# A change to a kernel

A Trainium2 kernel in raw Bass. Each change is traced through the code before it is run; then its result is given, and at the end why.

## The inputs

From the reference program:

~~~python
D_MODEL = 1024
BATCH = 1
SEQ = 512
DEPTH = 1
DEC_BATCH = 8
DEC_SEQ = 1
PAST_LEN = 4096
PAGE_SIZE = 128
N_META = 16
MLA_HEADS = 8
Q_LORA = 384
KV_LORA = 256
NOPE_DIM = 64
ROPE_DIM = 32
V_DIM = 64
ROPE_THETA = 10000.0
Q_BLOCK = 128
RET_HEADS = 4
RET_DK = 128
RET_DV = 128
RET_CHUNK = 128
D_FF = 2816
CONV_W = 3
LN_EPS = 1e-5
RMS_EPS = 1e-6
ALPHA = (2 * DEPTH) ** 0.25
BETA = (8 * DEPTH) ** -0.25
IN_SIZES = (Q_LORA, KV_LORA, ROPE_DIM, RET_HEADS * RET_DK, RET_HEADS * RET_DK, RET_HEADS * RET_DV, RET_HEADS * RET_DV, D_MODEL, D_MODEL)
N_IN = Q_LORA + KV_LORA + ROPE_DIM + 2 * RET_HEADS * RET_DK + 2 * RET_HEADS * RET_DV + 2 * D_MODEL
kernel_name = 'mla_retention_convffn_hybrid_step'
~~~

The reference program's inputs, by name, type and shape:

~~~text
x_prompt: float32 [1, 512, 1024]
x_sample: float32 [8, 1, 1024]
cache_kv_latent: float32 [1, 320, 128, 256]
cache_k_rope: float32 [1, 320, 128, 32]
state_retention: float32 [1, 8, 4, 128, 128]
state_ffn_conv: float32 [1, 8, 2, 2816]
page_table: int32 [8, 32]
meta_tokens: float32 [16, 1024]
ln0_g: float32 [1024]
ln0_b: float32 [1024]
w_in: float32 [1, 1024, 4768]
q_norm_g: float32 [1, 384]
kv_norm_g: float32 [1, 256]
w_uq: float32 [1, 384, 8, 96]
w_uk: float32 [1, 256, 8, 64]
w_uv: float32 [1, 256, 8, 64]
ret_gn_g: float32 [1, 512]
w_attn_out: float32 [1, 512, 1024]
w_ret_out: float32 [1, 512, 1024]
w_o: float32 [1, 1024, 1024]
ln1_g: float32 [1, 1024]
ln1_b: float32 [1, 1024]
w_ffn_in: float32 [1, 1024, 5632]
conv_w: float32 [1, 3, 2816]
conv_b: float32 [1, 2816]
w_ffn_out: float32 [1, 2816, 1024]
ln2_g: float32 [1, 1024]
ln2_b: float32 [1, 1024]
~~~

## The kernel

This version passes the check below. Parts that the changes do not touch are left out, as marked.

~~~python
from contextlib import ExitStack, contextmanager
import numpy as np
import concourse.bass as bass
from concourse import mybir
ALU = mybir.AluOpType
ACT = mybir.ActivationFunctionType
F32 = mybir.dt.float32
F32R = mybir.dt.float32r
I32 = mybir.dt.int32
AX = mybir.AxisListType.X
P = 128
D = 1024
KT = D // P
SEQ, META, DEC = 512, 16, 8
COLS = DEC + META + SEQ
HALF = COLS // 2
T0 = DEC + META
NT = 5
HEADS, NOPE, ROPE, VD = 8, 64, 32, 64
QD_ = NOPE + ROPE
QL, KVL = 384, 256
RH, RD = 4, 128
DFF = 2816
FT = DFF // P
PAGE, NPAGES = 128, 32
PAST = PAGE * NPAGES
NCH = 8
# ... lines 28 to 31 left out
OFF_Q, OFF_C, OFF_KR, OFF_RQ = 0, 384, 640, 672
OFF_RK, OFF_RV, OFF_RG = 1184, 1696, 2208
OFF_GA, OFF_GB = 2720, 3744
# ... lines 35 to 38 left out
def shape_constants():
# ... lines 40 to 64 left out
    sq[:, 0] = np.eye(P)
    sq[:, 1] = 1.0
    sq[:, 2] = 1.0 / P
# ... lines 68 to 74 stand in the diff
    m[:, 24] = i % 4
    m[:, 25] = 8 * (i % 4)
    for g in range(4):
        for j in range(HEADS):
            m[32 * g + j, 26 + HEADS * g + j] = 1.0
        for h in range(HEADS):
# ... lines 81 to 86 stand in the diff
    def __init__(self, sem, step=1, start=0):
        self.sem, self.step, self.n, self.term, self.inside = sem, step, start, 0, False
    def add(self, k=1):
        assert not k or not Count.looping or self.inside, f"not declared in the loop: {self.sem}"
        self.n += k
    def after(self, k=1):
        self.add(k)
        assert self.n > 0, f"a wait against zero: {self.sem}"
        return self.term + self.n * self.step
    looping = False
@contextmanager
def loop(eng, count, per):
    with eng.Fori(0, count) as i:
        begun = {}
        for c, k in per.items():
            begun[c], c.term, c.inside = c.n, i * (k * c.step), True
        Count.looping = True
        yield i
        Count.looping = False
        bad = {str(c.sem): (c.n - begun[c], k) for c, k in per.items() if c.n - begun[c] != k}
        assert not bad, f"counts per iteration differ (found, declared): {bad}"
    for c, k in per.items():
        c.n += (count - 1) * k
        c.term, c.inside = 0, False
def build(nc, ins, outs):
    ctx = ExitStack()
    with ctx:
# ... lines 114 to 120 left out
        def fixed(name, shape, dt=F32):
            n = int(np.prod(shape[1:])) * 4
            t = nc.alloc_sbuf_tensor_at(name, shape, dt, offset=base + top[0])
            top[0] += -(-n // 32) * 32
            return t
        XH = fixed("x_hi", [P, KT, COLS], F32R)
        XL = fixed("x_lo", [P, KT, COLS], F32R)
        RAW = fixed("w_raw", [P, 2, 8, SLOT_W])
        WH = fixed("w_hi", [P, 2, 8, SLOT_W], F32R)
        WL = fixed("w_lo", [P, 2, 8, SLOT_W], F32R)
        ab_off = top[0]
        AT = fixed("attn_T", [P, 4, COLS])
# ... lines 133 to 139 stand in the diff
        CSP = fixed("conv_last_T", [P, FT, 2])
        CSS = fixed("conv_new_T", [P, 2, FT, 4])
        QS = fixed("q_sample", [P, HEADS, DEC])
        EPS = fixed("eps", [P, 2])
# ... lines 144 to 148 left out
        PTI = fixed("page_table_rows", [P, DEC], I32)
        IDX = fixed("page_rows", [P, DEC, NCH + 1], I32)
        CN8 = fixed("latent_new_T", [P, 2, DEC])
        KR8 = fixed("rope_new_T", [P, DEC])
# ... lines 153 to 158 left out
        def plan(start, *items):
            got, off = [], start
            for name, shape, *dt in items:
                got.append(at(name, off, shape, *dt))
                off += -(-int(np.prod(shape[1:])) * 4 // 32) * 32
            return got, off
        IDENT, ONES, MEAN, CENTRE, CAUSAL = (SQ[:, j, :] for j in range(5))
        (XK,), e0 = plan(0, ("x_tok", [P, NT, D]))
        e0 = max(e0, 32768)
        (VR, CN, LN0), _ = plan(e0 + 21760, ("vec_rows", [P, 2, P]), ("conv_rows", [16, 2, 1408]), ("ln0_T", [P, 2 * KT]))
        (RR, HC, RQ, RK, RV, RG, SW, TP, RQD, KDEC, VTOK, KTOK0, VBLK, INT, IN0, RS, ST, OT, OC, OSQ,
         ORS), e1 = plan(
            e0, ("ret_rope", [P, 2, COLS]), ("ret_head", [P, RH, 2 * P + T0 + 8]), ("rq", [P, COLS]),
            ("rk", [P, COLS]), ("rv", [P, COLS]), ("rg", [P, COLS]), ("rot_swap", [P, COLS]),
            ("rot_tmp", [P, COLS]), ("rq_dec", [P, 4, P]), ("k_dec", [P, NT, P]), ("v_tok", [P, NT, P]),
            ("k_tok0", [P, P]), ("v_blocks", [P, DEC, P], F32R), ("inner", [P, 4, P]), ("inner0", [P, T0]),
            ("states", [P, NT, P]), ("state_s", [P, DEC, P]), ("o_T", [P, COLS]), ("o_cent", [P, COLS]),
# ... lines 176 to 188 stand in the diff
        assert PGC.shape[2] * KVL * 4 == 32768
        (PGR, SCB, PB, QRB, SSM, OL, SPART, OPART, QNW, QRW, RTT), e4 = plan(
            65536, ("pages_r", [P, 2, NPAGES, ROPE]),
# ... lines 192 to 224 left out
        PS = ctx.enter_context(nc.psum_tensor("PS", [P, 8, 512], F32))
        def pair(p, lo=0, hi=P):
            return PS[lo:hi, 2 * p:2 * p + 2, 0:HALF]
        def two(ap):
            return ap.rearrange("p (a b) -> p a b", a=2)
        def head_space(hh, lo, n, rows=P):
# ... lines 231 to 235 left out
        s_free = [sem(f"psum_free{p}") for p in range(4)]
        s_fa = [sem(f"psum_full_for_act{p}") for p in range(4)]
        s_fd = [sem(f"psum_full_for_dve{p}") for p in range(4)]
        s_act, s_dve, s_pool = sem("act_own_order"), sem("dve_own_order"), sem("pool_own_order")
        s_win = [sem(f"weights_landed{j}") for j in range(2)]
        s_whi, s_wsplit, s_done = sem("weights_hi"), sem("weights_split"), sem("slot_done")
# ... lines 242 to 262 left out
        S = sems
        w_in = ins["w_in"][0].rearrange("(k p) n -> p k n", p=P)
# ... lines 265 to 269 left out
        w_uq = ins["w_uq"][0].rearrange("(k p) h n -> p k h n", p=P)
        w_uk = ins["w_uk"][0].rearrange("(k p) h n -> p k (h n)", p=P)
        w_uv = ins["w_uv"][0].rearrange("(k p) h n -> p k (h n)", p=P)
        N_RET = 0
        N_LAT = N_RET + 2 * RH
        N_GATE = N_LAT + 3
# ... lines 276 to 290 left out
        def evac_cols(t):
            c0, r = tile_cols(t)
            return slice(c0, c0 + r), r
# ... lines 294 to 297 left out
        def _(sp):
            raw_free = Count(S["weights_split"])
            state_stored, sn, inner = Count(S["state_stored"], 16), Count(S["sn_ready"]), Count(S["inner_ready"])
            final_stored = Count(S["final_state_stored"], 16)
            out_stored = Count(S["out_stored"], 16)
# ... lines 303 to 307 left out
            def cols_slot(n, w, c0, c1, nk=8, k0=0, first=False):
                par = buf(n)
                slot(par, [(RAW[:, par, 0:nk, 0:P], w[:, k0:k0 + nk, bass.ds(c0, P)]),
                           (RAW[:, par, 0:nk, P:2 * P], w[:, k0:k0 + nk, bass.ds(c1, P)])], first)
# ... lines 312 to 333 left out
            def state_store(h):
                sp.wait_ge(inner.sem, inner.after())
                sp.dma_start(outs[4][0, 0, bass.ds(h, 1)].rearrange("h k v -> k (h v)"), RS[:, NT - 1, :]
                             ).then_inc(S["final_state_stored"], 16)
                sp.wait_ge(sn.sem, sn.after())
                sp.dma_start(sto_dram[:, :, bass.ds(h, 1), :].rearrange("k b h v -> k b (h v)"), ST[:]
                             ).then_inc(S["state_stored"], 16)
                sp.wait_ge(state_stored.sem, state_stored.after())
            state_load(0)
            sp.wait_ge(S["x_feat"], 5)
            sp.dma_start(xT_scr, XS[:]).then_inc(S["x_tok_stored"], 16)
# ... lines 345 to 351 left out
            cols_slot(N_LAT, w_in, OFF_Q, OFF_Q + P)
            par = (N_LAT + 1) % 2
            slot(par, [(RAW[:, par, :, 0:P], w_in[:, :, OFF_Q + 2 * P:OFF_Q + 3 * P]),
# ... lines 355 to 368 stand in the diff
                    src = w_uq[:, :, bass.ds(p * 2 + hh, 1), :].rearrange("p k h n -> p k (h n)")
                    sp.dma_start(UQ[:, :, hh, 0:QD_], src[:, :, 0:QD_]).then_inc(hw, 16)
                    sp.dma_start(UQ[:, :, hh, QD_:QD_ + 16], src[:, :, QD_ - 16:QD_]).then_inc(hw, 16)
# ... lines 372 to 384 stand in the diff
            store(outs[3][0, 0, 0:META, :], KRO[DEC:T0, 0, :])
# ... lines 386 to 396 stand in the diff
            cols_slot(N_MERGE + 2, w_ao, 0, P, 4)
            cols_slot(N_MERGE + 3, w_ao, 2 * P, 3 * P, 4)
            for j in range(2):
# ... lines 400 to 457 left out
        def _(pool):
# ... lines 459 to 466 left out
                ).then_inc(page_sem(b, c), 16)
            def rope_page(b):
                nc.gpsimd.indirect_dma_start(
# ... lines 470 to 481 stand in the diff
                chunk(1, c)
            def pace(b, c):
                if c >= 2:
# ... lines 485 to 514 left out
        def _(act):
            chain = Count(S["act_own_order"])
            landed = [Count(s_win[j], 16) for j in range(2)]
            reuse = Count(s_done)
            done = Count(s_done)
            fa = [Count(s_fa[p]) for p in range(4)]
            def hi(n, nk=8, first=False):
                par = buf(n)
                act.wait_ge(landed[par].sem, landed[par].after(2))
                if not first:
                    act.wait_ge(reuse.sem, reuse.after())
                nc.scalar.activation(WH[:, par, 0:nk], RAW[:, par, 0:nk], ACT.Copy).then_inc(s_whi, 1)
# ... lines 527 to 544 left out
            def feat(ks, t0, t1):
                cols = slice(tile_cols(t0)[0], sum(tile_cols(t1)))
                for k in ks:
                    src = PS[:, 4 + k // 2, 256 * (k % 2):256 * (k % 2) + 256] if t0 else PS[:, 2, T0 * k:T0 * (k + 1)]
                    last = nc.scalar.activation(XS[:, k, cols], src, ACT.Identity, scale=LN0[:, k:k + 1],
                                                bias=LN0[:, KT + k:KT + k + 1])
# ... lines 551 to 575 left out
            k_feat, q_feat, head_done = Count(S["k_feat"]), Count(S["q_feat"]), Count(S["head_done"])
            def swap(scale):
                for lo in (0, 64):
                    ins_ = nc.scalar.activation(two(SW[lo:lo + 64, :]), pair(0, 64 - lo, 128 - lo), ACT.Copy,
                                                scale=scale)
                ins_.then_inc(S["swap_ready"], 1)
            def centred():
                act.wait_ge(fa[2].sem, fa[2].after())
                nc.scalar.activation(two(OC[:]), pair(2), ACT.Copy)
                nc.scalar.activation(two(OSQ[:]), pair(2), ACT.Square).then_inc(S["sq_ready"], 1)
            def deviation():
                act.wait_ge(fa[3].sem, fa[3].after())
                nc.scalar.activation(two(ORS[:]), pair(3), ACT.Sqrt, bias=EPS[:, 0:1]).then_inc(S["sd_ready"], 1)
            sample_rows = Count(S["sample_rows"])
            def sample_rows_back():
                act.wait_ge(sample_rows.sem, sample_rows.after())
                nc.scalar.activation(SOUT[:], PS[:, 6, 0:P], ACT.Copy).then_inc(S["rows_back"], 1)
            def ret_head(prev, n_next):
# ... lines 594 to 601 left out
                act.wait_ge(done.sem, done.after())
                nc.scalar.activation(two(RV[:]), pair(1), ACT.Copy).then_inc(s_free[1], 1)
# ... lines 604 to 606 left out
                act.wait_ge(fa[0].sem, fa[0].after())
# ... lines 608 to 610 left out
                act.wait_ge(done.sem, done.after())
                if prev:
                    act.wait_ge(head_done.sem, head_done.after())
                nc.scalar.activation(two(RG[:]), pair(1), ACT.Silu).then_inc(S["g_ready"], 1)
            ret_head(False, 2)
# ... lines 616 to 655 stand in the diff
            act.sem_inc(S["gate_stored0"], 16)
            act.sem_inc(S["gate_stored1"], 16)
            def gate(g, p):
                s, m, half = g // 4, (g // 2) % 2, g % 2
                if g % 4 == 3:
                    act.wait_ge(done.sem, done.after())
                else:
                    act.wait_ge(gate_full.sem, gate_full.after())
                if g % 4 == 0:
                    act.wait_ge(stored[s].sem, stored[s].after())
                ins_ = nc.scalar.activation(SG[:, s, m, half * HALF:(half + 1) * HALF], PS[:, half, 0:HALF],
                                            ACT.Tanh, scale=0.5)
                ins_.then_inc(S[f"gate_free{half}"], 1)
# ... lines 669 to 672 left out
            def exps(s):
# ... lines 674 to 676 left out
                at_ = 16 * hh
                nc.scalar.activation(EX[0:r, hh, 0:w], head_space(hh, 0, w, r), ACT.Exp, bias=SMX[0:r, at_:at_ + 1],
                                     accum_out=SMX[0:r, at_ + 4:at_ + 5]).then_inc(S["exp_ready"], 1)
            def probs_back(s):
                t, hh = divmod(s, 2)
                act.wait_ge(probs_turned.sem, probs_turned.after())
# ... lines 683 to 686 left out
                nc.scalar.activation(PTS[0:META, hh, 0, 0:r], head_space(hh, 0, r, META), ACT.Copy
                                     ).then_inc(S["probs_back"], 1)
            def hi_quarter(n, q):
                par, k = buf(n), slice(2 * q, 2 * q + 2)
                if q == 0:
                    act.wait_ge(landed[par].sem, landed[par].after(2))
                    act.wait_ge(reuse.sem, reuse.after())
                last = nc.scalar.activation(WH[:, par, k], RAW[:, par, k], ACT.Copy)
# ... lines 695 to 703 stand in the diff
                gate(2, p)
                for s in range(2 * NT):
                    probs_back(s)
                    if s % 2:
                        gate(3 + s // 2, p)
                    if s and s + 1 < 2 * NT:
# ... lines 710 to 718 stand in the diff
                act.wait_ge(ct.sem, ct.after())
                nc.scalar.activation(CT[:, c].rearrange("p a b -> p (a b)"),
                                     PS[:, 0:2, :].rearrange("p a b -> p (a b)"), ACT.Copy
                                     ).then_inc(S["ct_act"], 1)
            def exp_sample(par):
                act.wait_ge(shifted.sem, shifted.after())
                nc.scalar.activation(PB[:, par, 0:33], SCB[:, par], ACT.Exp, scale=SCALE).then_inc(S["exp_s"], 1)
            def parts_back(a):
                act.wait_ge(scored.sem, scored.after(2))
                nc.scalar.activation(SPART[:, a, :], PS[:, 4 + a, 0:P], ACT.Copy).then_inc(S["parts_back"], 1)
# ... lines 729 to 875 left out
        def _(dve):
# ... lines 877 to 881 left out
            def lo(n, nk=8):
                par = buf(n)
                dve.wait_ge(whi.sem, whi.after())
                V.tensor_tensor(WL[:, par, 0:nk], RAW[:, par, 0:nk], WH[:, par, 0:nk].bitcast(F32), ALU.subtract
                                ).then_inc(s_wsplit, 1)
# ... lines 887 to 1025 left out
                ins_.then_inc(S["inner_ready"], 1)
            V.memset(QBL[:], 0.0)
            ret_head(0, False)
# ... lines 1029 to 1045 stand in the diff
            hd = Count(S["head_done"])
            dve.wait_ge(hd.sem, hd.after(RH))
            R0, R1 = slice(64, 96), slice(96, 128)
            def rotated(p, j):
                dve.wait_ge(chain.sem, chain.after(0))
                V.tensor_tensor(two(TQ[R0, 0, :]), pair(p, 96, 128), two(MR[R1, :]), ALU.mult)
                V.tensor_tensor(two(TQ[R0, 1, :]), pair(p, 64, 96), two(MR[R0, :]), ALU.mult).then_inc(chain.sem, 1)
                dve.wait_ge(chain.sem, chain.after())
            rotated(1, 0)
            for j in range(2):
                V.tensor_tensor(KTB[R0, j, :], TQ[R0, 0, :], TQ[R0, 1, :], ALU.add).then_inc(chain.sem, 1)
                chain.add()
# ... lines 1058 to 1064 stand in the diff
            dve.wait_ge(chain.sem, chain.after())
# ... lines 1066 to 1092 stand in the diff
                t, hh = divmod(s, 2)
                dve.wait_ge(scores.sem, scores.after())
                r, w = tile_cols(t)[1], score_width(t)
# ... lines 1096 to 1104 left out
            def normalise(s):
# ... lines 1106 to 1108 left out
                at_ = 16 * hh
# ... lines 1110 to 1113 left out
            def attn_pair(p):
# ... lines 1115 to 1129 left out
                V.tensor_copy(UKT[0:64].rearrange("p a b c -> p (a b c)"), PS[0:64, 6, :]).then_inc(S["uk_T_ready"], 1)
# ... lines 1131 to 1135 left out
                last.then_inc(s_free[3], 1)
# ... lines 1137 to 1140 left out
                for s in range(2, 2 * NT):
                    maxima(s)
                    normalise(s)
                    if s >= 6:
                        lo_quarter(N_GATE, s - 6)
                dve.wait_ge(fd[1].sem, fd[1].after())
# ... lines 1147 to 1155 stand in the diff
            lat_turned = Count(S["lat_turned"])
            def stage_query(b):
                par = b % 2
# ... lines 1159 to 1230 left out
            attn_done = Count(S["attn_done"], start=1)
# ... lines 1232 to 1485 left out
        def _(pe):
# ... lines 1487 to 1489 left out
            def tile(par, m, nk, xh, xl, k0, p, done=None, start=True, stop=True, halves=(0, 1), ks=None):
                for k in ks or range(nk):
                    for w, xs in ((WH, (xh, xl)), (WL, (xh,))):
                        for j, x in enumerate(xs):
                            for half in halves:
                                bank = 2 * p + half
                                last = T.matmul(PS[:, bank, 0:HALF], w[:, par, k, m * P:(m + 1) * P],
                                                x[:, k0 + k, half * HALF:(half + 1) * HALF],
                                                start=start and k == 0 and w is WH and j == 0,
                                                stop=stop and k == nk - 1 and w is WL)
                if done is not None:
                    last.then_inc(done, 1)
            def small(p, lhs, rhs, done):
                for half in range(2):
                    for i, (a, b) in enumerate(zip(lhs, rhs)):
                        last = T.matmul(PS[:, 2 * p + half, 0:HALF], a, b[:, half * HALF:(half + 1) * HALF],
                                        start=i == 0, stop=i == len(lhs) - 1)
                last.then_inc(done, 1)
# ... lines 1508 to 1552 left out
            def outputs():
                pe.wait_ge(inner.sem, inner.after())
                for t in range(1, NT):
                    out = PS[:, 6, P * (t - 1):P * t]
                    T.matmul(out, VTOK[:, t, :], INT[:, t - 1, :], start=True, stop=False)
                    T.matmul(out, RS[:, t - 1, :], RQD[:, t - 1, :], start=False, stop=True)
                T.matmul(PS[:, 7, 0:T0], VTOK[0:T0, 0, :], IN0[0:T0, :], start=True, stop=True).then_inc(s_fd[3], 1)
                for j in range(2):
                    last = T.matmul(PS[:, 4 + j, :], KS[0:96, :],
                                    VBLK[0:96, 4 * j:4 * j + 4, :].rearrange("p b v -> p (b v)"), start=True, stop=True)
                last.then_inc(s_fd[2], 1)
            def sample_out():
                pe.wait_ge(sn.sem, sn.after())
                for b in range(DEC):
                    rows_ = slice(32 * (b % 4), 32 * (b % 4) + 32)
                    last = T.matmul(PS[rows_, 6, 0:P], QBL[:, b, :], ST[:, b, :], start=b < 4, stop=b >= 4,
                                    skip_group_check=True)
                last.then_inc(S["sample_rows"], 1)
            rows_back = Count(S["rows_back"])
            def sample_sum():
                pe.wait_ge(rows_back.sem, rows_back.after())
                T.matmul(PS[:, 7, 32:32 + DEC], SOUT[:], SMALL[:, 58:58 + DEC], start=True, stop=True).then_inc(s_fd[3], 1)
            def centre():
                pe.wait_ge(ot.sem, ot.after())
                small(2, [CENTRE], [OT], s_fa[2])
            def variance():
                pe.wait_ge(sq.sem, sq.after())
                small(3, [MEAN], [OSQ], s_fa[3])
            def ret_head(prev):
# ... lines 1582 to 1606 left out
                for t in range(1, NT):
                    c, _ = evac_cols(t)
# ... lines 1609 to 1619 left out
                last.then_inc(s_fd[3], 1)
# ... lines 1621 to 1623 left out
                for t in range(1, NT):
                    c, _ = evac_cols(t)
                    T.matmul(PS[:, 4, P * (t - 1):P * t], RK[:, c], RQ[:, c], start=True, stop=True)
                    last = T.matmul(PS[:, 5, P * (t - 1):P * t], KDEC[:, t, :], VTOK[:, t, :], start=True, stop=True)
                last.then_inc(s_fd[2], 1)
                T.matmul(PS[0:T0, 6, 0:T0], RK[:, 0:T0], RQ[:, 0:T0], start=True, stop=True)
                T.matmul(PS[:, 6, P:2 * P], KDEC[0:T0, 0, :], VTOK[0:T0, 0, :], start=True, stop=True
                         ).then_inc(s_fd[3], 1)
            ret_head(False)
# ... lines 1633 to 1683 stand in the diff
                    if g % 4 == 0:
                        pe.wait_ge(split.sem, split.after())
                    pe.wait_ge(gate_free[half].sem, gate_free[half].after())
# ... lines 1687 to 1693 left out
                if 7 in k_range:
                    last.then_inc(s_done if g % 4 == 3 else S["gate_full"], 1)
            def scores(s):
# ... lines 1697 to 1706 left out
            def turn_probs(s):
# ... lines 1708 to 1715 left out
                last.then_inc(S["probs_turned"], 1)
            def weigh(t):
                r = tile_cols(t)[1]
                for k in range(t + 1):
                    w = P if k else META
                    for hh in range(2):
                        rows_ = slice(64 * hh, 64 * hh + 64)
                        out = PS[rows_, 2, P * (t - 1):P * t] if t else PS[rows_, 3, 0:T0]
# ... lines 1724 to 1738 stand in the diff
                    c, r = evac_cols(t)
                    if t == 0:
                        c, r = slice(DEC, T0), META
# ... lines 1742 to 1744 left out
                last.then_inc(s_fd[2], 1)
                for hh in range(2):
                    for k in range(2):
# ... lines 1748 to 1754 stand in the diff
                    for hh in range(2):
                        last = T.matmul(PS[:, 6, (2 * k + hh) * DEC:(2 * k + hh + 1) * DEC], UKT[0:NOPE, hh, k, :],
                                        QT[0:NOPE, hh, 0:DEC], start=True, stop=True)
                last.then_inc(s_fd[3], 1)
                gate(2, range(4))
                pe.wait_ge(free[2].sem, free[2].after())
                pe.wait_ge(free[3].sem, free[3].after())
# ... lines 1762 to 1764 left out
                for s in range(2 * NT):
                    turn_probs(s)
                    gate(3 + s // 2, range(4 * (s % 2), 4 * (s % 2) + 4))
                    pe.wait_ge(probs_back.sem, probs_back.after())
                    if s + 2 < 2 * NT:
                        scores(s + 2)
# ... lines 1771 to 1784 stand in the diff
            pe.wait_ge(gate_free[0].sem, gate_free[0].after())
            pe.wait_ge(gate_free[1].sem, gate_free[1].after())
# ... lines 1787 to 2117 left out
def kernel(**inputs):
# ... lines 2119 to 2124 left out
    for name in _INS:
        a = _np.ascontiguousarray(inputs[name])
        arrays[f"in_{name}_dram"] = a
        ins[name] = nc.dram_tensor(f"in_{name}_dram", a.shape, _mybir.dt.from_np(a.dtype), kind="ExternalInput").ap()
# ... lines 2129 to 2133 left out
~~~

## The check

Each version is built for the chip and then run in the instruction-level simulator with its race detector on. The run must end, and the outputs must be finite and agree with the reference within bounds. A version can fail by a data race, a semaphore race, a deadlock, NaN or inf, wrong values, a read of memory that it has not written, or a refusal by the build. The simulator fills memory that was never written with NaN and refuses most reads of bytes that still belong to an earlier tile. The race detector takes semaphore waits and drains, with what follows from them, as order. Queue order serves between TensorE's matmuls and transposes, except in the row-tile case below; on another engine it does not order a compute instruction's write after an earlier compute instruction's read, whatever the distance. It also counts as data races, when nothing orders them, two engines on one PSUM bank and 32-partition quadrant, reads included; two matmuls from different row tiles of one tiling mode into one bank and quadrant; and two Pool instructions in which different Q7 cores both read or both write the same 16 partitions, the cores being counted from each operand's start partition. A wait on an engine's compute instruction covers its earlier compute instructions. Most reads of SBUF or PSUM bytes last written under another tensor's name are refused, padding included.

## Change 1, to the kernel above

~~~diff
--- before.py
+++ after.py
@@ -68,7 +68,7 @@
     sq[:, 3] = np.eye(P) - 1.0 / P
     sq[:, 4] = np.where(i[None, :] <= i[:, None], 0.0, NEG)
     c["square"] = sq
-    m = np.zeros((P, 74), f32)
+    m = np.zeros((P, 82), f32)
     jj = np.arange(META)
     m[DEC:T0, 0:META] = np.where(jj[None, :] <= jj[:, None], 0.0, NEG)
     m[0:DEC, 16:24] = np.where(np.eye(DEC) > 0, 0.0, NEG)
@@ -81,6 +81,7 @@
             m[32 * g + h, 58 + h] = 1.0
             if g < 3:
                 m[32 * g + h, 66 + h] = 1.0
+    m[:, 74:82] = 8 * (i % 4)[:, None] + np.arange(NCH)[None, :]
     c["small"] = m
     return c
 class Count:
@@ -133,7 +134,7 @@
         BT = fixed("ret_T", [P, 4, COLS])
         TT = nc.alloc_sbuf_tensor_at("sum_T", [P, KT, COLS], F32, offset=base + ab_off)
         SQ = fixed("square_consts", [P, 5, P])
-        SMALL = fixed("small_consts", [P, 74])
+        SMALL = fixed("small_consts", [P, 82])
         VT = fixed("vectors_T", [P, 9])
         CV = fixed("conv_T", [P, 88])
         PV = fixed("conv_prev_T", [P, FT, 2 * DEC])
@@ -176,13 +177,17 @@
             ("o_sq", [P, COLS]), ("o_rstd", [P, COLS]))
         (KS, VS, QBL, SOUT), _ = plan(
             101152, ("k_stack", [P, P], F32R), ("v_stack", [P, P], F32R), ("q_diag", [P, DEC, 32]), ("state_rows", [P, P]))
-        (CTOK, QN, CNT, MR, KRT, KRO, UQ, UK, TQ, QT, KTB, VB, UKT, SG), e2 = plan(
-            32768, ("c_tok", [P, NT, KVL]), ("q_lat", [P, 3, COLS]), ("c_lat", [P, 2, COLS]),
-            ("mla_rope", [P, COLS]), ("k_rope_T", [P, COLS]), ("k_rope_tok", [P, NT, ROPE]),
-            ("w_uq", [P, 3, 2, P]), ("w_uk", [P, 2, P]), ("rope_tmp", [P, 2, COLS]), ("q_heads", [P, 2, COLS]),
-            ("k_heads", [P, 2, COLS]), ("v_pair", [P, NT, P]), ("w_uk_T", [P, 2, 2, P]),
+        (QN, CNT, MR, QSQ, RIN, TQ), e2 = plan(
+            0, ("q_lat", [P, 3, COLS]), ("c_lat", [P, 2, COLS]), ("mla_rope", [P, COLS]), ("lat_sq", [P, 3, COLS]),
+            ("lat_rms", [P, COLS]), ("rope_tmp", [P, 2, COLS]))
+        assert e2 <= e0
+        (CTOK, _, KTB, _, KRT, KRO, UQ, UK), e2 = plan(
+            32768, ("c_tok", [P, NT, KVL]), ("gap0", [P, 944]), ("k_heads", [P, 2, COLS]), ("gap1", [P, 128]),
+            ("k_rope_T", [P, COLS]), ("k_rope_tok", [P, NT, ROPE]), ("w_uq", [P, 3, 2, P]), ("w_uk", [P, 2, P]))
+        (QT, _, VB, UKT, SG), e2 = plan(
+            61920, ("q_heads", [P, 2, COLS]), ("gap2", [P, 1072]), ("v_pair", [P, NT, P]), ("w_uk_T", [P, 2, 2, P]),
             ("gate_out", [P, 2, 2, COLS]))
-        (QSQ, RIN), _ = plan(e2, ("lat_sq", [P, 3, COLS]), ("lat_rms", [P, COLS]))
+        assert e2 == e1
         (EX, PTS), e3 = plan(e2, ("probs", [P, 2, 528]), ("probs_T", [P, 2, NT, P]))
         (PGC,), _ = plan(0, ("pages_c", [P, 2, NPAGES, KVL]))
         (CTX, QAB, UV), e3b = plan(e3, ("c_tok0", [T0, KVL]), ("q_abs", [P, 2, DEC, HEADS]), ("w_uv", [P, 2, 512]))
@@ -355,14 +360,11 @@
                        (RAW[:, par, :, P:P + 96], w_in[:, :, OFF_KR - 64:OFF_KR + ROPE])])
             sp.dma_start(RAW[:, par, :, P + 96:P + 112], w_in[:, :, OFF_KR + 16:OFF_KR + 32]).then_inc(S["kr_landed"], 16)
             sp.dma_start(RAW[:, par, :, P + 112:P + 128], w_in[:, :, OFF_KR:OFF_KR + 16]).then_inc(S["kr_landed"], 16)
-            state_store(RH - 1)
-            sp.wait_ge(final_stored.sem, final_stored.after(RH))
-            cols_slot(N_LAT + 2, w_in, OFF_C, OFF_C + P)
-            head_done = Count(S["head_done"])
-            sp.wait_ge(head_done.sem, head_done.after(RH))
             sp.wait_ge(S["x_tok_stored"], 16)
             sp.dma_start(MR[64:P, :], consts["mla_rope"].ap()).then_inc(S["idx_in"], 16)
             sp.dma_start(UV[:], w_uv).then_inc(S["idx_in"], 16)
+            cols_slot(N_LAT + 2, w_in, OFF_C, OFF_C + P)
+            state_store(RH - 1)
             def head_weights(p):
                 hw = S["head_w_landed"]
                 for hh in range(2):
@@ -372,13 +374,18 @@
                     sp.dma_start(UQ[:, :, hh, QD_ + 16:P], src[:, :, NOPE:NOPE + 16]).then_inc(hw, 16)
                 sp.dma_start(UK[:], w_uk[:, :, bass.ds(p * P, P)]).then_inc(hw, 16)
             head_weights(0)
-            tok_out = Count(S["tok_out_ready"])
             def store(dst, src):
                 sp.dma_start(dst, src).then_inc(S["out_stored"], 16)
             proj_done = Count(S["proj_done"])
             cols_slot(N_GATE, w_in, OFF_GA, OFF_GA + P)
             cols_slot(N_GATE + 1, w_in, OFF_GB, OFF_GB + P)
-            sp.wait_ge(tok_out.sem, tok_out.after())
+            with loop(sp, 3, {raw_free: 2, proj_done: 1}) as i:
+                sp.wait_ge(proj_done.sem, proj_done.after())
+                head_weights(i + 1)
+                cols_slot(N_GATE, w_in, i * 2 * P + (OFF_GA + 2 * P), i * 2 * P + (OFF_GA + 3 * P))
+                cols_slot(N_GATE + 1, w_in, i * 2 * P + (OFF_GB + 2 * P), i * 2 * P + (OFF_GB + 3 * P))
+            sp.wait_ge(s_free[3], 6)
+            sp.wait_ge(S["tok_out_ready"], 1)
             store(outs[2][0, 0, 0:META, :], CTX[DEC:T0, :])
             store(outs[2][0, 0, META:, :].rearrange("(t p) c -> p t c", p=P), CTOK[:, 1:NT, :])
             store(outs[6][0, :, 0, :], CTX[0:DEC, :])
@@ -386,11 +393,6 @@
             store(outs[3][0, 0, META:, :].rearrange("(t p) c -> p t c", p=P), KRO[:, 1:NT, :])
             store(outs[7][0, :, 0, :], KRO[0:DEC, 0, :])
             store(outs[9][0, :, 0, :], ins["state_ffn_conv"][0, :, 1, :])
-            with loop(sp, 3, {raw_free: 2, proj_done: 1}) as i:
-                sp.wait_ge(proj_done.sem, proj_done.after())
-                head_weights(i + 1)
-                cols_slot(N_GATE, w_in, i * 2 * P + (OFF_GA + 2 * P), i * 2 * P + (OFF_GA + 3 * P))
-                cols_slot(N_GATE + 1, w_in, i * 2 * P + (OFF_GB + 2 * P), i * 2 * P + (OFF_GB + 3 * P))
             sp.wait_ge(out_stored.sem, out_stored.after(7))
             cols_slot(N_MERGE, w_ro, 0, P, 4)
             cols_slot(N_MERGE + 1, w_ro, 2 * P, 3 * P, 4)
@@ -470,12 +472,13 @@
                     out=PGR[:, b % 2, :, :].rearrange("p r c -> p (r c)"), out_offset=None, in_=rope_rows,
                     in_offset=bass.IndirectOffsetOnAxis(ap=IDX[:, b, NCH:NCH + 1], axis=0)
                 ).then_inc(S[f"rope_pages{b % 2}"], 16)
-            idx = Count(S["idx_ready"])
-            pool.wait_ge(idx.sem, idx.after())
+            pool.wait_ge(S["idx_ready"], 1)
+            pool.wait_ge(S["uk_T_ready"], 4)
             for c in range(NCH):
                 chunk(0, c)
             attn_done = Count(S["attn_done"], start=1)
             pool.wait_ge(attn_done.sem, attn_done.after(4))
+            pool.wait_ge(S["out_stored"], 16 * 7)
             rope_page(0)
             rope_page(1)
             for c in range(2):
@@ -616,40 +619,41 @@
             with loop(act, RH - 1, {landed[0]: 2, landed[1]: 2, reuse: 2, done: 2, fa[0]: 2, fa[2]: 1, fa[3]: 1,
                                     q_feat: 1, k_feat: 1, head_done: 1, sample_rows: 1}):
                 ret_head(True, 2)
-            sample_rows_back()
-            centred()
-            deviation()
             kr = Count(S["kr_landed"], 16)
             act.wait_ge(kr.sem, kr.after(2))
             hi(N_LAT + 1)
-            act.wait_ge(head_done.sem, head_done.after())
-            act.wait_ge(S["x_tok_stored"], 16)
-            act.wait_ge(S["state_stored"], 16 * RH)
-            act.wait_ge(S["final_state_stored"], 16 * RH)
             act.wait_ge(fa[0].sem, fa[0].after())
             nc.scalar.activation(two(QN[:, 0, :]), pair(0), ACT.Copy).then_inc(s_free[0], 1)
+            sample_rows_back()
             act.wait_ge(done.sem, done.after())
             nc.scalar.activation(two(QN[:, 1, :]), pair(1), ACT.Copy).then_inc(s_free[1], 1)
+            hi(N_LAT + 2)
+            centred()
+            act.wait_ge(s_free[0], 2)
+            act.wait_ge(s_free[1], 2 + RH)
+            nc.scalar.activation(QSQ[:, 0:2, :], QN[:, 0:2, :], ACT.Square)
             act.wait_ge(fa[0].sem, fa[0].after())
-            nc.scalar.activation(two(QN[:, 2, :]), pair(0), ACT.Copy).then_inc(chain.sem, 1)
-            chain.add()
-            act.wait_ge(chain.sem, chain.after(0))
-            nc.scalar.activation(QSQ[:], QN[:], ACT.Square).then_inc(S["lat_sq"], 1)
-            hi(N_LAT + 2)
+            nc.scalar.activation(two(QN[:, 2, :]), pair(0), ACT.Copy).then_inc(s_free[0], 1)
+            act.wait_ge(s_free[0], 3)
+            nc.scalar.activation(QSQ[:, 2, :], QN[:, 2, :], ACT.Square).then_inc(S["lat_sq"], 1)
+            deviation()
+            act.wait_ge(done.sem, done.after())
+            hi(N_GATE)
             act.wait_ge(fa[2].sem, fa[2].after())
             nc.scalar.activation(two(RIN[:]), pair(2), ACT.Sqrt, bias=EPS[:, 1:2], scale=1.0 / QL
                                  ).then_inc(S["lat_sd"], 1)
-            act.wait_ge(done.sem, done.after())
             act.wait_ge(fa[0].sem, fa[0].after())
             nc.scalar.activation(two(CNT[:, 0, :]), pair(0), ACT.Copy).then_inc(s_free[0], 1)
             act.wait_ge(done.sem, done.after())
             nc.scalar.activation(two(CNT[:, 1, :]), pair(1), ACT.Copy).then_inc(chain.sem, 1)
+            act.wait_ge(s_free[0], 4)
             act.wait_ge(chain.sem, chain.after())
             nc.scalar.activation(QSQ[:, 0:2, :], CNT[:], ACT.Square).then_inc(S["lat_sq"], 1)
-            hi(N_GATE)
-            act.wait_ge(fa[3].sem, fa[3].after())
-            nc.scalar.activation(two(QSQ[:, 2, :]), pair(3), ACT.Sqrt, bias=EPS[:, 1:2], scale=1.0 / KVL
+            act.wait_ge(fa[1].sem, fa[1].after())
+            nc.scalar.activation(two(QSQ[:, 2, :]), pair(1), ACT.Sqrt, bias=EPS[:, 1:2], scale=1.0 / KVL
                                  ).then_inc(S["lat_sd"], 1)
+            act.wait_ge(head_done.sem, head_done.after())
+            act.wait_ge(S["x_tok_stored"], 16)
             gate_full = Count(S["gate_full"])
             stored = [Count(S[f"gate_stored{j}"], 16) for j in range(2)]
             nmax, probs_turned = Count(S["nmax_ready"]), Count(S["probs_turned"])
@@ -695,9 +699,11 @@
                 if q == 3:
                     last.then_inc(s_whi, 1)
             turn_free = Count(S["gate_free1"], start=1)
-            def gate_pair(p):
+            def gate_pair(p, first=False):
+                if first:
+                    gate(0, p)
                 hi(N_GATE + 1)
-                for g in range(2):
+                for g in range(1 if first else 0, 2):
                     gate(g, p)
                 exps(0)
                 exps(1)
@@ -710,9 +716,10 @@
                         exps(s + 1)
                     if 2 <= s < 6:
                         hi_quarter(N_GATE, s - 2)
-            with loop(act, 4, {landed[0]: 2, landed[1]: 2, reuse: 2, done: 2, gate_full: 6, stored[0]: 1,
-                               stored[1]: 1, nmax: 2 * NT, probs_turned: 2 * NT, turn_free: 4}) as p:
-                gate_pair(p)
+            gate_pair(0, True)
+            with loop(act, 3, {landed[0]: 2, landed[1]: 2, reuse: 2, done: 2, gate_full: 6, stored[0]: 1,
+                               stored[1]: 1, nmax: 2 * NT, probs_turned: 2 * NT, turn_free: 4}) as i:
+                gate_pair(i + 1)
             ct, scored, shifted = Count(S["chunk_turned"]), Count(S["half_scored"]), Count(S["shifted"])
             rope_t = Count(S["rope_turned"])
             def even_back(c):
@@ -1029,17 +1036,14 @@
             with loop(dve, RH - 1, {whi: 2, chain: 11, tok: 1, swap_ready: 2, q_feat: 1, fd[2]: 3, fd[3]: 4, state_landed: 1,
                                     sd_ready: 1, g_ready: 1, final_stored: 1}) as i:
                 ret_head(i + 1, True)
+            lo(N_LAT + 1)
             outputs_back(RH - 1)
             sample_back()
-            for c in range(NCH):
-                V.tensor_scalar(IDX[:, :, c], PTI[:], 32.0, SMALL[:, 25:26], ALU.mult, ALU.add)
-            V.tensor_scalar(IDX[:, :, NCH], PTI[:], 4.0, SMALL[:, 24:25], ALU.mult, ALU.add).then_inc(chain.sem, 1)
-            dve.wait_ge(chain.sem, chain.after())
-            for c in range(1, NCH):
-                last = V.tensor_scalar(IDX[:, :, c], IDX[:, :, c], float(c), None, ALU.add)
-            last.then_inc(S["idx_ready"], 1)
+            V.scalar_tensor_tensor(IDX[:, :, 0:NCH], PTI[:].unsqueeze(2).to_broadcast([P, DEC, NCH]), 32.0,
+                                   SMALL[:, 74:82].unsqueeze(1).to_broadcast([P, DEC, NCH]), ALU.mult, ALU.add)
+            V.tensor_scalar(IDX[:, :, NCH], PTI[:], 4.0, SMALL[:, 24:25], ALU.mult, ALU.add).then_inc(S["idx_ready"], 1)
+            lo(N_LAT + 2)
             readout(RH - 1)
-            lo(N_LAT + 1)
             dve.wait_ge(done.sem, done.after(N_LAT + 2))
             mr = Count(S["idx_in"], 16)
             dve.wait_ge(mr.sem, mr.after(2))
@@ -1058,7 +1062,7 @@
             dve.wait_ge(chain.sem, chain.after(0))
             V.tensor_scalar(KTB[R0], KTB[R0], SCALE, None, ALU.mult)
             V.tensor_tensor(KRT[0:32, :], TQ[R0, 0, :], TQ[R0, 1, :], ALU.add).then_inc(s_free[1], 1)
-            lo(N_LAT + 2)
+            lo(N_GATE)
             lat_sd = Count(S["lat_sd"])
             dve.wait_ge(lat_sd.sem, lat_sd.after())
             V.reciprocal(RIN[:], RIN[:]).then_inc(chain.sem, 1)
@@ -1066,27 +1070,27 @@
             for j in range(3):
                 last = V.scalar_tensor_tensor(QN[:, j, :], QN[:, j, :], VT[:, j:1 + j], RIN[:], ALU.mult, ALU.mult)
             last.then_inc(S["lat_normed"], 1)
-            lo(N_GATE)
             dve.wait_ge(lat_sd.sem, lat_sd.after())
             V.reciprocal(QSQ[:, 2, :], QSQ[:, 2, :]).then_inc(chain.sem, 1)
             dve.wait_ge(chain.sem, chain.after())
             for j in range(2):
                 last = V.scalar_tensor_tensor(CNT[:, j, :], CNT[:, j, :], VT[:, 3 + j:4 + j], QSQ[:, 2, :],
                                               ALU.mult, ALU.mult)
+            last.then_inc(S["lat_normed"], 1)
             V.memset(KR8[:], 0.0).then_inc(chain.sem, 1)
-            dve.wait_ge(chain.sem, chain.after())
-            last2 = V.tensor_copy(KR8[0:32, :], KRT[0:32, 0:DEC])
-            last2.then_inc(chain.sem, 1)
-            dve.wait_ge(chain.sem, chain.after())
-            V.tensor_copy(CN8[:], CNT[:, :, 0:DEC]).then_inc(S["lat_normed"], 1)
-            dve.wait_ge(fd[2].sem, fd[2].after())
-            V.tensor_copy(CTOK[:, 1:NT, :].rearrange("p (a b) c -> p a (b c)", a=2), PS[:, 4:6, :]
-                          ).then_inc(s_free[2], 1)
-            dve.wait_ge(fd[3].sem, fd[3].after())
-            V.tensor_copy(CTX[:], PS[0:T0, 6, 0:KVL])
-            V.tensor_copy(KRO[0:T0, 0, :], PS[0:T0, 7, P:P + ROPE])
-            V.tensor_copy(KRO[:, 1:NT, :], PS[:, 7, 0:P].rearrange("p (t c) -> p t c", t=4)
-                          ).then_inc(S["tok_out_ready"], 1)
+            dve.wait_ge(S["state_stored"], 16 * RH)
+            dve.wait_ge(S["final_state_stored"], 16 * RH)
+            def tokens_back():
+                dve.wait_ge(chain.sem, chain.after(0))
+                V.tensor_copy(KR8[0:32, :], KRT[0:32, 0:DEC])
+                V.tensor_copy(CN8[:], CNT[:, :, 0:DEC])
+                dve.wait_ge(fd[2].sem, fd[2].after())
+                V.tensor_copy(CTOK[:, 1:NT, :].rearrange("p (a b) c -> p a (b c)", a=2), PS[:, 4:6, :]
+                              ).then_inc(s_free[2], 1)
+                dve.wait_ge(fd[3].sem, fd[3].after())
+                V.tensor_copy(CTX[:], PS[0:T0, 6, 0:KVL])
+                V.tensor_copy(KRO[0:T0, 0, :], PS[0:T0, 7, P:P + ROPE]).then_inc(S["tok_out_ready"], 1)
+                V.tensor_copy(KRO[:, 1:NT, :], PS[:, 7, 0:P].rearrange("p (t c) -> p t c", t=4)).then_inc(s_free[3], 1)
             proj, scores = Count(S["proj_done"]), Count(S["scores_full"])
             expd = Count(S["exp_ready"])
             def maxima(s):
@@ -1147,9 +1151,12 @@
                 at_p = AT[:, bass.ds(p, 1), :].rearrange("p a c -> p (a c)")
                 V.tensor_copy(at_p[:, DEC:T0], PS[:, 3, DEC:T0])
                 V.tensor_copy(at_p[:, T0:], PS[:, 2, :]).then_inc(S["attn_done"], 1)
-            with loop(dve, 4, {whi: 2, chain: 4 + 2 * NT * 2, fd[1]: 2, fd[2]: 2, fd[3]: 2, proj: 1,
-                               scores: 2 * NT, expd: 2 * NT}) as p:
-                attn_pair(p)
+            chain.add()
+            attn_pair(0)
+            tokens_back()
+            with loop(dve, 3, {whi: 2, chain: 4 + 2 * NT * 2, fd[1]: 2, fd[2]: 2, fd[3]: 2, proj: 1,
+                               scores: 2 * NT, expd: 2 * NT}) as i:
+                attn_pair(i + 1)
             ct_o, s_full, scored = Count(S["odd_turned"]), Count(S["s_full"]), Count(S["half_scored"])
             bank_free, mxt, mxs = Count(S["s_bank_free"]), Count(S["mx_turned"]), Count(S["mx_spread"])
             exp_s, sums, pv_full = Count(S["exp_s"]), Count(S["sum_spread"]), Count(S["pv_full"])
@@ -1633,51 +1640,39 @@
             with loop(pe, RH - 1, {split: 2, k_feat: 1, q_feat: 1, g_ready: 1, inner: 1, sn: 1, ot: 1, sq: 1, sd: 1,
                                    tok: 1, free[1]: 1, rows_back: 1}):
                 ret_head(True)
-            outputs()
-            sample_out()
-            sample_sum()
-            centre()
-            variance()
-            pe.wait_ge(sd.sem, sd.after())
-            pe.wait_ge(g_ready.sem, g_ready.after())
-            lat_sq, lat_sd, normed_l = Count(S["lat_sq"]), Count(S["lat_sd"]), Count(S["lat_normed"])
+            lat_sq, normed_l = Count(S["lat_sq"]), Count(S["lat_normed"])
             pe.wait_ge(split.sem, split.after())
             tile(0, 0, 8, XH, XL, 0, 0, s_fa[0])
-            tile(0, 1, 8, XH, XL, 0, 1, s_done)
+            outputs()
+            pe.wait_ge(g_ready.sem, g_ready.after())
+            tile(0, 1, 8, XH, XL, 0, 1, ks=range(4))
+            sample_out()
+            tile(0, 1, 8, XH, XL, 0, 1, s_done, ks=range(4, 8))
             pe.wait_ge(split.sem, split.after())
             pe.wait_ge(free[0].sem, free[0].after())
-            tile(1, 0, 8, XH, XL, 0, 0, s_fa[0])
+            tile(1, 0, 8, XH, XL, 0, 0, ks=range(2))
+            sample_sum()
+            tile(1, 0, 8, XH, XL, 0, 0, ks=range(2, 4))
+            centre()
+            tile(1, 0, 8, XH, XL, 0, 0, s_fa[0], ks=range(4, 8))
             pe.wait_ge(free[1].sem, free[1].after())
-            tile(1, 1, 8, XH, XL, 0, 1, s_done)
+            tile(1, 1, 8, XH, XL, 0, 1, ks=range(2))
+            variance()
+            tile(1, 1, 8, XH, XL, 0, 1, s_done, ks=range(2, 8))
+            pe.wait_ge(split.sem, split.after())
+            pe.wait_ge(free[0].sem, free[0].after())
+            tile(0, 0, 8, XH, XL, 0, 0, ks=range(4))
             pe.wait_ge(lat_sq.sem, lat_sq.after())
             small(2, [ONES] * 3, [QSQ[:, j, :] for j in range(3)], s_fa[2])
-            pe.wait_ge(split.sem, split.after())
-            tile(0, 0, 8, XH, XL, 0, 0, s_fa[0])
+            tile(0, 0, 8, XH, XL, 0, 0, s_fa[0], ks=range(4, 8))
             pe.wait_ge(free[1].sem, free[1].after())
             tile(0, 1, 8, XH, XL, 0, 1, s_done)
-            pe.wait_ge(lat_sq.sem, lat_sq.after())
-            small(3, [ONES] * 2, [QSQ[:, j, :] for j in range(2)], s_fa[3])
-            pe.wait_ge(lat_sd.sem, lat_sd.after(2))
-            pe.wait_ge(normed_l.sem, normed_l.after(2))
-            for t in range(1, NT):
-                c, _ = evac_cols(t)
-                for j in range(2):
-                    at_ = (t - 1) % 2 * KVL + j * P
-                    last = T.transpose(PS[:, 4 + (t - 1) // 2, at_:at_ + P], CNT[:, j, c], IDENT)
-            last.then_inc(s_fd[2], 1)
-            for j in range(2):
-                T.transpose(PS[0:T0, 6, j * P:(j + 1) * P], CNT[:, j, 0:T0], IDENT)
-            for t in range(1, NT):
-                c, _ = evac_cols(t)
-                T.transpose(PS[:, 7, ROPE * (t - 1):ROPE * t], KRT[0:ROPE, c], IDENT[0:ROPE, 0:ROPE])
-            T.transpose(PS[0:T0, 7, P:P + ROPE], KRT[0:ROPE, 0:T0], IDENT[0:ROPE, 0:ROPE]).then_inc(s_fd[3], 1)
-            tok_out = Count(S["tok_out_ready"])
             pe.wait_ge(free[0].sem, free[0].after())
             pe.sem_inc(S["gate_free0"], 1)
             pe.sem_inc(S["gate_free1"], 1)
             gate_free = [Count(S[f"gate_free{j}"]) for j in range(2)]
             head_w, uk_T, q_heads = Count(S["head_w_landed"], 16), Count(S["uk_T_ready"]), Count(S["q_heads_ready"])
-            probs, probs_back, attn = Count(S["probs_ready"]), Count(S["probs_back"]), Count(S["attn_done"])
+            probs, probs_back, attn = Count(S["probs_ready"]), Count(S["probs_back"]), Count(S["attn_done"], start=1)
             def gate(g, k_range=range(8)):
                 half = g % 2
                 if 0 in k_range:
@@ -1724,15 +1719,48 @@
                         last = T.matmul(out, VB[0:w, k, rows_], PTS[0:w, hh, k, 0:r], start=k == 0, stop=k == t,
                                         skip_group_check=True)
                 return last
-            def attn_pair(p):
+            def project_queries(hh):
+                small(2 + hh, [UQ[:, k, hh, :] for k in range(3)], [QN[:, k, :] for k in range(3)], s_fd[2 + hh])
+            def project_keys():
+                small(1, [UK[:, k, :] for k in range(2)], [CNT[:, k, :] for k in range(2)], s_fd[1])
+            def first_projections():
+                gate(0)
+                pe.wait_ge(lat_sq.sem, lat_sq.after())
+                small(1, [ONES] * 2, [QSQ[:, j, :] for j in range(2)], s_fa[1])
                 pe.wait_ge(head_w.sem, head_w.after(7))
-                pe.wait_ge(free[2].sem, free[2].after())
-                small(2, [UQ[:, k, 0, :] for k in range(3)], [QN[:, k, :] for k in range(3)], s_fd[2])
-                pe.wait_ge(free[3].sem, free[3].after())
-                small(3, [UQ[:, k, 1, :] for k in range(3)], [QN[:, k, :] for k in range(3)], s_fd[3])
+                pe.wait_ge(normed_l.sem, normed_l.after())
+                project_queries(0)
+                pe.wait_ge(sd.sem, sd.after())
+                project_queries(1)
+                pe.wait_ge(normed_l.sem, normed_l.after())
+                project_keys()
+                gate(1)
+            def projections():
+                pe.wait_ge(head_w.sem, head_w.after(7))
+                for hh in range(2):
+                    pe.wait_ge(free[2 + hh].sem, free[2 + hh].after())
+                    project_queries(hh)
                 pe.wait_ge(attn.sem, attn.after())
-                small(1, [UK[:, k, :] for k in range(2)], [CNT[:, k, :] for k in range(2)], s_fd[1])
+                project_keys()
                 gate(0)
+            def turn_tokens():
+                for t in range(1, NT):
+                    c, _ = evac_cols(t)
+                    for j in range(2):
+                        at_ = (t - 1) % 2 * KVL + j * P
+                        last = T.transpose(PS[:, 4 + (t - 1) // 2, at_:at_ + P], CNT[:, j, c], IDENT)
+                last.then_inc(s_fd[2], 1)
+                for j in range(2):
+                    T.transpose(PS[0:T0, 6, j * P:(j + 1) * P], CNT[:, j, 0:T0], IDENT)
+                for t in range(1, NT):
+                    c, _ = evac_cols(t)
+                    T.transpose(PS[:, 7, ROPE * (t - 1):ROPE * t], KRT[0:ROPE, c], IDENT[0:ROPE, 0:ROPE])
+                T.transpose(PS[0:T0, 7, P:P + ROPE], KRT[0:ROPE, 0:T0], IDENT[0:ROPE, 0:ROPE]).then_inc(s_fd[3], 1)
+            def attn_pair(p, first=False):
+                if first:
+                    first_projections()
+                else:
+                    projections()
                 pe.wait_ge(free[2].sem, free[2].after())
                 pe.wait_ge(free[3].sem, free[3].after())
                 for t in range(NT):
@@ -1748,7 +1776,8 @@
                         last = T.transpose(PS[0:NOPE, 6, (2 * hh + k) * P:(2 * hh + k + 1) * P],
                                            UK[:, k, hh * NOPE:(hh + 1) * NOPE], IDENT)
                 last.then_inc(S["proj_done"], 1)
-                gate(1)
+                if not first:
+                    gate(1)
                 pe.wait_ge(uk_T.sem, uk_T.after())
                 pe.wait_ge(q_heads.sem, q_heads.after())
                 for k in range(2):
@@ -1771,14 +1800,16 @@
                     if s % 2:
                         last = weigh(s // 2)
                 last.then_inc(s_fd[1], 1)
-                pe.sem_inc(s_free[2], 1)
-                pe.sem_inc(s_free[3], 1)
-            pe.wait_ge(tok_out.sem, tok_out.after())
-            pe.sem_inc(s_free[3], 1)
+                if first:
+                    turn_tokens()
+                else:
+                    pe.sem_inc(s_free[2], 1)
+                    pe.sem_inc(s_free[3], 1)
             pe.sem_inc(S["attn_done"], 1)
-            with loop(pe, 4, {head_w: 7, free[2]: 3, free[3]: 3, split: 2, gate_free[0]: 4, gate_free[1]: 4, uk_T: 1,
-                              q_heads: 1, probs: 2 * NT, probs_back: 2 * NT, attn: 1}) as p:
-                attn_pair(p)
+            attn_pair(0, True)
+            with loop(pe, 3, {head_w: 7, free[2]: 3, free[3]: 3, split: 2, gate_free[0]: 4, gate_free[1]: 4, uk_T: 1,
+                              q_heads: 1, probs: 2 * NT, probs_back: 2 * NT, attn: 1}) as i:
+                attn_pair(i + 1)
             pe.wait_ge(attn.sem, attn.after())
             pe.wait_ge(free[2].sem, free[2].after())
             pe.wait_ge(free[3].sem, free[3].after())
~~~

### Trace

1. The hunks in order.
- Constants: `m` and `SMALL` go from 74 to 82 columns. Columns 74:82 hold 8*(i%4)+c.
- Plans: `QN, CNT, MR, QSQ, RIN, TQ` move to offset 0. `CTOK, KTB, KRT, KRO, UQ, UK` start at 32768 with gaps. `QT, VB, UKT, SG` start at 61920.
- SP: `state_store(RH - 1)` comes after slot N_LAT+2. The waits on `final_stored` and `head_done` go. The token stores move after the head-weight loop, behind `s_free[3]` at 6 and `tok_out_ready` at 1.
- Pool: new waits on `uk_T_ready` 4 and `out_stored` 112.
- ACT: the latent evacuations interleave with the last retention tail. `lat_sd` number two uses pair 1. The `head_done` wait moves late. Pair 0 of the attention loop is peeled.
- DVE: the IDX computation is fused, `lo` calls move, and `tokens_back` comes after attention pair 0.
- PE: latent tiles interleave with `outputs`, `sample_out`, `centre` and `variance`. `turn_tokens` comes after pair 0, and pair 0 is peeled.

2. Constants and IDX. Does the fused op match? The old code gave 32*PTI + 8*(i%4), plus c. The new addend column c is 8*(i%4)+c, so the values agree, and they are small enough to be exact in fp32. `unsqueeze(1)` broadcasts it over DEC. The `idx_ready` increment sits on the later DVE instruction, and a wait covers the earlier ones. Legal and equal.

3. Layout in bytes. One [P, COLS] row is 2144.
- Plan at 0: QN 0-6432, CNT -10720, MR -12864, QSQ -19296, RIN -21440, TQ -25728. This is below e0 = 32768.
- Retention from 32768: RR -37056, HC (288 columns x 4 heads) -41664, RQ -43808, RK -45952, RV -48096, RG -50240, SW -52384, TP -54528, RQD -56576, KDEC -59136, VTOK -61696, KTOK0 -62208, VBLK -66304, INT -68352, IN0 -68448, RS -71008, ST -75104, OT -77248, OC -79392, OSQ -81536, ORS -83680 = e1.
- New: CTOK -37888, gap0 -41664, KTB -45952, gap1 -46464, KRT -48608, KRO -49248, UQ -52320, UK -53344.
- Second: QT 61920-66208, gap2 -70496, VB -73056, UKT -75104, SG -83680. So e2 == e1 and the assert holds.

4. Some overlaps that matter. KTB lies on RQ and RK. KRT lies on RV and RG. UQ 49248-52320 lies on RG (48096-50240) and SW. UK lies on SW and TP. SG lies on OT, OC, OSQ and ORS. Each new writer needs an order after the last retention reader.

5. KTB and KRT are written by DVE after `dve.wait_ge(done.sem, done.after(N_LAT + 2))` and `dve.wait_ge(hd.sem, hd.after(RH))`. The former, value 10, means PE finished tile(1,1) and hence all reads of RQ, RK and RV. The latter covers `readout(3)`. These two close.

6. SG is written by ACT's first gate. `act.wait_ge(head_done.sem, head_done.after())` stands before it and gives 4 after the loop's three. OT, OC, OSQ and ORS are done with by then, so SG is ordered.

7. UQ and UK are written by SP's `head_weights(0)`. What stands before it? The SP sequence is slot N_LAT+1, the `kr_landed` DMAs, `x_tok_stored` 16, MR, UV, `cols_slot(N_LAT + 2, ...)`, `state_store(RH - 1)`, then `sp.dma_start(UQ[:, :, hh, 0:QD_], ...)`. The diff removes `sp.wait_ge(head_done.sem, head_done.after(RH))`, and `head_weights` shows no wait of its own.

8. Can some other wait imply the readout? `state_store(3)` waits for `inner_ready`, `sn_ready` and its own `state_stored`. `inner_ready` comes before PE's `outputs()`, and `sn_ready` comes before PE's `sample_out()`. The slot wait before N_LAT+2 is on an earlier `weights_split`, at most that of N_LAT+1. DVE issues `lo(N_LAT + 1)` before `outputs_back(RH - 1)`. None of these follows `readout(3)`.

9. Does `readout` really read RG? Its body is left out. ACT's ret_head however shows `if prev: act.wait_ge(head_done.sem, head_done.after())` directly before `nc.scalar.activation(two(RG[:]), pair(1), ACT.Silu)`. That wait protects the previous head's RG until `head_done`. DVE's loop also declares `g_ready: 1` and `sd_ready: 1`. So the gate is consumed in the stage that raises `head_done`, after `variance` and `deviation`.

10. The timing. On PE, `variance()` comes after tile(0,0), `outputs`, tile(0,1), tile(1,0) and part of tile(1,1). ACT's `deviation()` follows it, and then DVE reads. SP's path needs only `inner`, `sn` and one store. The Trainium skill's DMA page says the ordering a kernel author has is the completion semaphore, and none links these two. UQ 49248-50240 is RG columns 288 to 535 on all 128 partitions, so the DMA writes bytes that DVE still has to read. Nothing orders them in either direction. The bytes would usually be overwritten first, which also spoils the values and puts them under another name, but the unordered pair is the root.

11. Remaining places: ACT's QN at 0. XK's readers finished before the features were made. The location of XS is left out, so the late `x_tok_stored` wait on ACT cannot be judged.

12. QSQ chain. `s_free[0]` at 2 covers QN[0], and `s_free[1]` at 2+RH is meant to cover QN[1]. The latter's count depends partly on left-out lines. For `lat_sd` number two, ACT writes QSQ[:,2] after PE's pair-1 sum. PE's earlier read of QSQ row 2 was covered by `fa[2]`. This closes.

13. Pool at slot 0 (0-32768) waits for `uk_T_ready` 4. DVE raises it after `proj_done` of pair 3, when PE has read QN and CNT. Pool at slot 1 and PGR waits for `attn_done` and 7 stores. These look ordered.

14. Tokens. PE adds nothing to `s_free[2]` or `s_free[3]` in pair 0, and `tokens_back` adds one to each. That keeps three per pair, so `s_free[3]` at 6 comes after it. SP's loop needs three `proj_done`, which do not depend on the stores, so no cycle appears.

15. Weighing. The counts and space agree, and the loops progress. The one fault found is the UQ load into RG with the `head_done` wait gone, unordered on every schedule. The forecast is a data race between SP's head-weight DMA and the last retention readout on DVE. A stale-name read or wrong values would be the next symptoms.

Verdict before the run: it fails with a data race (chance of passing: 9 in 100).

### Result

The version failed with a data race.

~~~text
RaceCondition: Single-core race (core 0)
READ(rg_84) without proper synchronization with prior op WRITE(w_uq_116) that updates head_w_landed to 16, but this READ only waited on head_w_landed >= 0. The prior op is SDMA packets on HWDGE queue of SP (qSPDynamicHW) engines 0,1,2,3,4,5,6,7,8,9,10,11,12,13,14,15 (#53 on engine 0).
Prior Instruction I-271 :  SP DMACopy wait:S[state_stored]>=64 out=[dt.float32@w_uq_116_set:[[768, 128], [256, 3], [1, 96]]] in=[dt.float32@in_w_uq_dram_set:[[768, 128], [98304, 3], [1, 96]]] queue=qSPDynamicHW mode=Copy oob_is_err=True cce_op=AluOpType.bypass single_packet=False ant_dge_precooked=True  update:S[head_w_landed]+=16
Current Instruction I-2337 : DVE TensorScalarPtr wait:S[dve_own_order]>=59 out=[dt.float32@ret_T_55_set+1608:[[2144, 128], [1, 536]]] in=[dt.float32@o_cent_97_set:[[536, 128], [1, 536]], dt.float32@vectors_T_59_set+8:[[9, 128], [1, 1]], dt.float32@rg_84_set:[[536, 128], [1, 536]]] op0=AluOpType.mult reverse0=False op1=AluOpType.mult reverse1=False apply_transpose=False is_tensor_scalar_addr=False is_scalar_tensor_tensor=True is_tensor_tensor_scan=False negate_second_output=False  update:S[head_done]++1
Prior Instruction Traceback:
  File
~~~

## Trying a fix

Steps 7 and 10 found it. I-271 is `head_weights(0)`'s first `UQ` load, ordered only by `state_stored` at 64; I-2337 is the last readout, reading `rg` into `ret_T` at 1608 = 3 x 536 and raising `head_done`. The load needs the wait for four such increments.

~~~diff
--- before.py
+++ after.py
@@ -374,4 +374,5 @@
                     sp.dma_start(UQ[:, :, hh, QD_ + 16:P], src[:, :, NOPE:NOPE + 16]).then_inc(hw, 16)
                 sp.dma_start(UK[:], w_uk[:, :, bass.ds(p * P, P)]).then_inc(hw, 16)
+            sp.wait_ge(S["head_done"], RH)
             head_weights(0)
             def store(dst, src):
~~~

The fourth `head_done` follows the last readout on DVE, so the loads over `RG`, `SW` and `TP` come after it. Slot N_LAT+2 and the last state store are issued before the wait, and neither the readout nor its producers need a later load, so no cycle is seen. The risk is a second fault that the race hid: the absolute thresholds on `s_free[0]`, `s_free[1]` and `s_free[3]` rest on left-out counts. Chance of passing: 70 in 100.

The patched version passed the check.

The run confirms that the restored wait orders the head-weight loads after the last readout. The patched version was not run on a chip. It cures the fault and keeps the new layout, but gives up the overlap of these loads with the readout. The two `N_GATE` slot loads queued behind them on SP are held back too, which their own buffers do not need. The counts behind the `s_free` thresholds stay left out, so a pass shows no race there but recounts nothing.

## Why change 1 failed

A DMA that overwrites a buffer read by another engine's compute instructions needs a wait that follows the last reader. The race detector takes semaphore waits and drains as order, and the Trainium skill's DMA page names the completion semaphore as the ordering an author has. Before the change, `sp.wait_ge(head_done.sem, head_done.after(RH))` stood before these loads, and `UQ` (then bytes 53536 to 56608) did not lie on `RG`; the change both moved `UQ` onto `RG` and removed the wait. On a chip (not run) the weights could land in RG before the readout, giving wrong retention outputs, or the load could come late and be harmless.

The trace in hindsight. The forecast was right and by the real cause. Steps 7 to 10 decided it. Step 9 inferred the RG read from ACT's guard because `readout` is left out; the message confirms it. Step 10's "would usually be overwritten first" was a guess; in the failing run the message names the write as the prior op and the read as the current one. Steps 11 and 12 left XS and the `s_free[1]` count open; the patched version keeps those lines unchanged, and the check raised nothing there, but the left-out lines were not recounted. The trace named no second fault, and the run of the patched version showed none.

To carry over. When a change re-plans overlapping buffers or removes a wait before DMA loads, compute the byte range of each load's destination and require a remaining order that puts the load after the last read and the last write of those bytes under their old names.
